# A change to a kernel

A Trainium2 kernel in Tile. Each change is traced through the code before it is run; then its result is given, and at the end why.

## The inputs

From the reference program:

~~~python
D_MODEL = 1024
BATCH = 1
SEQ = 512
DEPTH = 2
HEAD_DIM = 64
D_FF = 2816
ROPE_THETA = 10000.0
NORM_EPS = 1e-6
NEG_INF = -1e30
A_HEADS = 4
A_VDIM = 2 * HEAD_DIM
A_OUT = A_HEADS * A_VDIM
A_QBLOCK = 128
A_SIZES = (2 * A_HEADS * HEAD_DIM, 2 * A_HEADS * HEAD_DIM, A_OUT)
A_COLS = sum(A_SIZES)
B_HEADS = 8
B_DIM = B_HEADS * HEAD_DIM
B_W_RANK = 64
B_A_RANK = 64
B_G_RANK = 128
B_GN_EPS = 64e-5
B_SIZES = (B_DIM, B_DIM, B_DIM, B_W_RANK, B_A_RANK, B_G_RANK)
B_COLS = sum(B_SIZES)
AB_COLS = A_COLS + B_COLS
C_HEADS = 8
C_KV_GROUPS = 2
C_HPG = C_HEADS // C_KV_GROUPS
C_OUT = C_HEADS * HEAD_DIM
C_KVW = C_KV_GROUPS * HEAD_DIM
CMP_BLOCK = 32
CMP_STRIDE = 16
CMP_HIDDEN = 256
SLC_BLOCK = 64
N_SELECT = 16
WINDOW = 512
C_QBLOCK = 64
FORCE_BONUS = 1e4
C_SIZES = (C_OUT, C_KVW, C_KVW, C_KVW, C_KVW, C_KVW, C_KVW, 3 * C_HEADS)
C_COLS = sum(C_SIZES)
D_HEADS = 4
D_QK = 64
D_V = 128
D_OUT = D_HEADS * D_V
D_CHUNK = 64
D_CONV = 4
D_COLS = sum(D_SIZES)
~~~

The reference program's inputs, by name, type and shape:

~~~text
x: float32 [1, 512, 1024]
ffa_norm: float32 [2, 1024]
ffa_gate: float32 [2, 1024, 2816]
ffa_up: float32 [2, 1024, 2816]
ffa_down: float32 [2, 2816, 1024]
mix_norm: float32 [2, 1024]
ffb_norm: float32 [2, 1024]
ffb_gate: float32 [2, 1024, 2816]
ffb_up: float32 [2, 1024, 2816]
ffb_down: float32 [2, 2816, 1024]
ab_w_in: float32 [1, 1024, 3328]
ab_w_out: float32 [1, 1024, 1024]
diff_lam: float32 [1, 4, 64]
diff_subln: float32 [1, 128]
rwkv_mu: float32 [1, 1792]
rwkv_w0: float32 [1, 512]
rwkv_w2: float32 [1, 64, 512]
rwkv_a0: float32 [1, 512]
rwkv_a2: float32 [1, 64, 512]
rwkv_g2: float32 [1, 128, 512]
rwkv_kk: float32 [1, 512]
rwkv_ka: float32 [1, 512]
rwkv_rk: float32 [1, 8, 64]
rwkv_lnw: float32 [1, 512]
rwkv_lnb: float32 [1, 512]
cd_w_in: float32 [1, 1024, 2848]
cd_w_out: float32 [1, 1024, 1024]
nsa_pe_k: float32 [1, 32, 64]
nsa_w1_k: float32 [1, 2048, 256]
nsa_w2_k: float32 [1, 256, 64]
nsa_pe_v: float32 [1, 32, 64]
nsa_w1_v: float32 [1, 2048, 256]
nsa_w2_v: float32 [1, 256, 64]
mlstm_conv_w: float32 [1, 4, 512]
mlstm_conv_b: float32 [1, 512]
mlstm_ig_b: float32 [1, 4]
mlstm_fg_b: float32 [1, 4]
mlstm_norm: float32 [1, 512]
final_norm: float32 [1024]
~~~

## The kernel

This version passes the check below. Parts that the changes do not touch are left out, as marked.

~~~python
import math
from contextlib import ExitStack, contextmanager
import numpy as np
import concourse.bass as bass
import concourse.tile as tile
from concourse import mybir
F32 = mybir.dt.float32
FR = mybir.dt.float32r
BF = mybir.dt.bfloat16
AF = mybir.ActivationFunctionType
ALU = mybir.AluOpType
AX = mybir.AxisListType
P = 128
T = 512
NT = T // P
D = 1024
KD = D // P
DFF = 2816
NF = DFF // P
HF = NF // 2
EPS = 1e-6
NEG = -1e30
LC = 64
NCH = T // LC
EH = math.exp(-0.5)
N_CMP = 31
LEVELS = (2, 4, 8, 16, 32)
def _rope(pos):
    inv = (10000.0 ** (-np.arange(0, 64, 2, dtype=np.float32) / 64)).astype(np.float32)
    ang = np.asarray(pos, np.float32)[:, None] * inv[None, :]
    ang = np.concatenate([ang, ang], axis=-1).astype(np.float32)
    sgn = np.concatenate([-np.ones(32, np.float32), np.ones(32, np.float32)])
    cos, sin = np.cos(ang).T, np.sin(ang).T
    return np.tile(cos, (2, 1)), np.tile(sin, (2, 1)), np.tile(sin * sgn[:, None], (2, 1))
def _pack(parts):
    cols, at = [], {}
    n = 0
    for name, a in parts:
        a = np.asarray(a, np.float32).reshape(P, -1)
        at[name] = (n, a.shape[1])
        n += a.shape[1]
        cols.append(a)
    return np.ascontiguousarray(np.concatenate(cols, axis=1)), at
def _constants():
    p = np.arange(P)
    c128 = np.arange(P)
    s, t = (p % LC)[:, None], np.arange(LC)[None, :]
    main = [
        ("ident", np.eye(P)),
        ("ones", np.ones((P, P))),
        ("causal", np.where(c128[None, :] <= p[:, None], 0.0, NEG)),
        ("causal_t", np.where(p[:, None] <= c128[None, :], 0.0, NEG)),
    ]
    cos, sin, sins = _rope(np.arange(T))
    rope = [("cos", cos), ("sin", sins)]
    rwkv = [
        ("blk", (p[:, None] // LC == c128[None, :] // LC)),
        ("score", np.concatenate([s < t, s <= t], axis=1)),
        ("lower", s > t),
        ("x1", (t % 2 == 1) & (s == t - 1)),
        ("y1", (s % 2 == 1) & (t == s - 1)),
        ("eye2", s == t),
        ("lev", np.stack([(t // b % 2 == 1) & (s // b == t // b - 1) for b in LEVELS], axis=1)),
        ("reset", np.tile((np.arange(T) % LC != 0), (P, 1))),
    ]
    end = 16 * np.arange(N_CMP) + 31
    ccos, csin, _ = _rope(end)
    tok = np.arange(NT)[None, :, None] * P + p[:, None, None]
    valid = np.zeros((P, NT, 32), bool)
    valid[:, :, :N_CMP] = end[None, None, :] <= tok
    nsa = [
        ("ccos", np.concatenate([ccos, np.zeros((P, 1))], axis=1)),
        ("csin", np.concatenate([csin, np.zeros((P, 1))], axis=1)),
        ("cadd", np.where(valid, 0.0, NEG)),
        ("cmul", valid),
        ("sel", np.where(p[:, None] == np.arange(4 * P)[None, :] // P, 1.0, 0.0)),
    ]
    return {"main": _pack(main), "rope": _pack(rope), "rwkv": _pack(rwkv), "nsa": _pack(nsa)}
CONST = _constants()
HALF = (slice(0, 64), slice(64, 128))
LAM0 = 0.8 - 0.6 * math.exp(-0.3 * 0)
H64 = lambda ap: ap.rearrange("p (c t) -> p c t", t=LC)
BUFS = {
    "raw": 3, "wsp": 3, "tmp": 3, "xi": NT, "g": 2, "u": 2, "hhi": HF, "hlo": HF,
    "rkv": 4, "wag": 2, "tr": 6, "tg": 2, "pc": 2, "AR": 2, "Sr0": 2, "Sr1": 2, "X": 3, "Y": 2, "w1": 2, "S": 3, "Sq": 2,
    "bonus": 1, "qk": 2, "sm_m": 4, "sm_e": 2, "smT": 1, "z": 2, "ss": 2, "junk": 1,
    "mqk": 4, "mvt": 2, "og": 4, "mw": 4, "mz": 2, "nq": 4, "nk": 2, "nv": 2, "ce": 2, "cst": 2, "cet": 2, "non": 4, "nz": 2,
    "tn": 2, "junk1": 2, "oc": 2, "om": 2, "oa": 1, "ob": 1,
}
BANKS0 = {"mm": 2, "pi": 2, "pc": 1, "py": 1, "s": 2}
BANKS1 = {"mm": 2, "s": 2, "t": 2, "ov": 1, "ms": 1}
AHEAD = {"inv": 500, "chain": 1000}
ORDER0 = [("in", 0), ("prep", 0), ("in", 1), ("inv", 0), ("din", 0), ("chain", 0), ("in", 2), ("inv", 1), ("attn", 0),
          ("chain", 1), ("din", 1), ("in", 3), ("inv", 2), ("attn", 1), ("chain", 2), ("out", 0),
          ("inv", 3), ("din", 2), ("attn", 2), ("chain", 3), ("out", 1), ("din", 3), ("attn", 3), ("out", 2), ("out", 3)]
class Trunk:
    def __init__(self, ctx, tc, a):
        self.tc, self.nc, self.a = tc, tc.nc, a
        nc = self.nc
        pool = lambda name, bufs, **kw: ctx.enter_context(tc.tile_pool(name=name, bufs=bufs, **kw))
# ... lines 101 to 103 left out
        self.raw = pool("raw", BUFS["raw"])
# ... lines 105 to 110 left out
        main, at = self.load_const(self.cp, "main")
        self.ident, self.ones = main["ident"], main["ones"]
        self.eps = self.cp.tile([P, 1], F32, name="eps")
        nc.vector.memset(self.eps, EPS)
        self.identb = self.cp.tile([P, P], BF, name="identb")
        nc.vector.tensor_copy(self.identb, self.ident)
        self.causal = self.cp.tile([P, P], BF, name="causal")
        nc.vector.tensor_copy(self.causal, main["causal"])
        self.causal_t = main["causal_t"]
    @contextmanager
    def phase(self, name, **banks):
        with self.tc.tile_pool(name=name, bufs=1, reuse_waits="tile") as pool, \
                self.tc.tile_pool(name=name + "_ps", bufs=1, space=bass.MemoryType.PSUM, reuse_waits="tile") as ps:
            self.pool, self.ps, self.banks = pool, ps, banks
            yield pool
    def psum(self, tag="mm"):
        return self.ps.tile([P, T], F32, name="ps", tag="ps_" + tag, bufs=self.banks[tag])
    def temp(self):
        return self.tmp.tile([P, T], F32, name="t", tag="t")
    def tile(self, name, shape=(P, T), dt=F32):
        return self.pool.tile(list(shape), dt, name=name, bufs=BUFS.get(name, 1))
    def log_exp_table(self):
        self.tc.keep_in_program_order(self.nc.scalar.preload_act_table_set("natural_log_exp_and_others"))
    def load_const(self, pool, name):
        arr, at = CONST[name]
        t = pool.tile([P, arr.shape[1]], F32, name=f"c_{name}")
        self.nc.sync.dma_start(t, self.a[f"c_{name}"])
        return {k: t[:, o:o + n] for k, (o, n) in at.items()}, at
    def load_vectors(self):
        nc, a = self.nc, self.a
        rows = [
            ("ffa", a["ffa_norm"].rearrange("l (r p) -> (l r) p", p=P), 16),
            ("mix", a["mix_norm"].rearrange("l (r p) -> (l r) p", p=P), 16),
# ... lines 144 to 147 left out
            ("a0", a["rwkv_a0"][0].rearrange("(r p) -> r p", p=P), 4),
            ("kk", a["rwkv_kk"][0].rearrange("(r p) -> r p", p=P), 4),
            ("ka", a["rwkv_ka"][0].rearrange("(r p) -> r p", p=P), 4),
            ("rk", a["rwkv_rk"][0].rearrange("(r h) p -> r (h p)", h=2), 4),
# ... lines 152 to 167 left out
        self.vecs = self.cp.tile([P, total], F32, name="vecs")
        nc.vector.tensor_copy(self.vecs, p[:, :total])
    def vec(self, name, i):
        c = self.vat[name] + i
        return self.vecs[:, c:c + 1]
    def mm3(self, out, w, x, start, stop):
        mm = self.nc.tensor.matmul
        mm(out, w[0], x[0], start=start, stop=False)
        mm(out, w[0], x[1], start=False, stop=False)
        mm(out, w[1], x[0], start=False, stop=stop)
    def weights(self, srcs, shape):
# ... lines 179 to 181 left out
        raw = self.raw.tile([P, D], F32, name="wraw")
# ... lines 183 to 186 left out
        hi = self.wsp.tile([P, D], FR, name="whi")
        lo = self.wsp.tile([P, D], FR, name="wlo")
# ... lines 189 to 191 left out
    def column_weights(self, w, *cols):
        if len(cols) == 1 and isinstance(cols[0], int):
            cols = ((0, cols[0], P),)
        return self.weights([(o, w[:, c:c + n].rearrange("(k p) c -> p k c", p=P)) for o, c, n in cols], (KD, P))
    def split_x(self, src, k, scale=None):
        nc = self.nc
        hi = self.xwp.tile([P, T], FR, name="xhi", tag="xhi")
        lo = self.xwp.tile([P, T], FR, name="xlo", tag="xlo")
        if scale is None:
            nc.scalar.activation(hi, src, AF.Copy)
            nc.vector.tensor_sub(lo, src, hi.bitcast(F32))
        else:
            nc.scalar.activation(hi, src, AF.Copy, scale=scale)
            nc.vector.scalar_tensor_tensor(lo, src, scale, hi.bitcast(F32), op0=ALU.mult, op1=ALU.subtract)
        return hi, lo
    def set_x(self, k, xt, norm=None):
# ... lines 208 to 217 left out
        if k == KD - 1 and norm is not None:
# ... lines 219 to 222 left out
            self.rstd = self.cp.tile([P, T], F32, name="rstd")
            nc.vector.reciprocal(self.rstd, s)
    def load_x(self, norm):
        nc = self.nc
        with self.phase("start", mm=8):
            self.load_vectors()
            xs = []
            for t in range(NT):
                xi = self.tile("xi", (P, D))
                nc.sync.dma_start(xi, self.a["x"][0, t * P:(t + 1) * P, :])
                xs.append(xi)
            for k in range(KD):
# ... lines 235 to 237 left out
                xt = self.xp.tile([P, T], F32, name="x")
                nc.vector.tensor_copy(xt, p)
                self.set_x(k, xt, norm)
    def ffn(self, wg, wu, wd, norm):
        nc = self.nc
        with self.phase("ffn", mm=8):
            for half in range(2):
                hs = []
                for i in range(HF):
                    ft = half * HF + i
                    ws = [self.column_weights(w, ft * P) for w in (wg, wu)]
                    pg, pu = self.psum(), self.psum()
                    cut = KD - 1 if ft == 0 else KD
                    for k0, k1 in ((0, cut), (cut, KD)):
                        for p, w in zip((pg, pu), ws):
                            for k in range(k0, k1):
                                self.mm3(p, (w[0][:, k], w[1][:, k]), self.xw[k], k == 0, k == KD - 1)
                    g = self.tile("g")
                    nc.vector.tensor_mul(g, pg, self.rstd)
                    nc.scalar.activation(g, g, AF.Silu)
                    u = self.tile("u")
                    nc.vector.tensor_mul(u, pu, self.rstd)
                    nc.vector.tensor_mul(u, u, g)
                    hi, lo = self.tile("hhi", dt=FR), self.tile("hlo", dt=FR)
                    nc.scalar.activation(hi, u, AF.Copy)
                    nc.vector.tensor_sub(lo, u, hi.bitcast(F32))
                    hs.append((hi, lo))
                for dp in range(0, KD, 2):
                    pd = [self.psum(), self.psum()]
                    for i0 in range(0, HF, 4):
                        n = min(4, HF - i0)
                        r0 = (half * HF + i0) * P
                        w = self.weights([(0, wd[r0:r0 + n * P, dp * P:dp * P + 256].rearrange(
                            "(k p) c -> p k c", p=P))], (n, 256))
                        for j, p in enumerate(pd):
                            for i in range(n):
                                self.mm3(p, (w[0][:, i, j * P:j * P + P], w[1][:, i, j * P:j * P + P]), hs[i0 + i],
                                         i0 + i == 0, i0 + i == HF - 1)
                    for j, p in enumerate(pd):
                        x = self.x[dp + j]
                        nc.vector.scalar_tensor_tensor(x, p, 0.5, x, op0=ALU.mult, op1=ALU.add)
                        if half:
                            self.set_x(dp + j, x, norm)
    def project(self, *cols):
        w = self.column_weights(self.w_in, *cols)
        p = self.psum("mm")
        for k in range(KD):
            self.mm3(p, (w[0][:, k], w[1][:, k]), self.xw[k], k == 0, k == KD - 1)
        return p
    def scaled(self, name, *cols, scale=None):
        p = self.project(*cols)
        t = self.tile(name) if name else self.temp()
        if scale is None:
            self.nc.vector.tensor_mul(t, p, self.rstd)
        else:
            self.nc.vector.scalar_tensor_tensor(t, p, scale, self.rstd, op0=ALU.mult, op1=ALU.mult)
        return t
    def out_project(self, w, rows, outs, last, norm):
        nc = self.nc
        os_, ws = [], []
        ohi = self.wsp.tile([P, D], FR, name="whi")
        olo = self.wsp.tile([P, D], FR, name="wlo")
        for i, (r, o) in enumerate(zip(rows, outs)):
            hi, lo = ohi[:, i * T:(i + 1) * T], olo[:, i * T:(i + 1) * T]
            nc.scalar.activation(hi, o, AF.Copy)
            nc.vector.tensor_sub(lo, o, hi.bitcast(F32))
            os_.append((hi, lo))
            ws.append(self.weights([(0, w[r * P:(r + 1) * P, :].rearrange("p (k c) -> p k c", k=KD))], (KD, P)))
        for d in range(KD):
            p = self.psum("mm")
            for i, (ow, w_) in enumerate(zip(os_, ws)):
                self.mm3(p, (w_[0][:, d], w_[1][:, d]), ow, i == 0, i == len(os_) - 1)
            x = self.x[d]
            nc.vector.tensor_add(x, x, p)
            if last:
                self.set_x(d, x, norm)
    def rope(self, t, out_name, temp):
        nc = self.nc
        sw = self.tile(temp) if temp else self.temp()
        for b in range(4):
            nc.sync.dma_start(sw[b * 32:b * 32 + 32, :], t[(b ^ 1) * 32:(b ^ 1) * 32 + 32, :])
        out = self.tile(out_name)
        nc.vector.tensor_mul(sw, sw, self.trig["sin"])
        nc.vector.tensor_mul(out, t, self.trig["cos"])
        nc.vector.tensor_add(out, out, sw)
        return out
    def to_tokens(self, t, out, stream, rows=P):
        nc = self.nc
        p = self.psum(stream)
        for i in range(NT):
            nc.tensor.transpose(p[:, i * rows:(i + 1) * rows], t[:rows, i * P:(i + 1) * P], self.ident[:rows, :rows])
        nc.scalar.activation(out, p[:, :NT * rows].rearrange("p (a b) -> p a b", b=rows), AF.Copy)
        return out
    def to_columns(self, toks, stream):
        p = self.psum(stream)
        for i, t in enumerate(toks):
            self.nc.tensor.transpose(p[:, i * P:(i + 1) * P], t, self.ident)
        return p
    def softmax_rows(self, q, k, i, z):
        nc = self.nc
        n = (i + 1) * P
        s = self.psum("s")
        nc.tensor.matmul(s[:, :n], q[:, i * P:n], k[:, :n], start=True, stop=False)
        nc.tensor.matmul(s[:, i * P:n], self.identb, self.causal, start=False, stop=True)
        m = self.tile("sm_m", (P, 1))
        nc.vector.tensor_reduce(m, s[:, :n], AX.X, ALU.max, negate=True)
        e = self.tile("sm_e")
        nc.scalar.activation(e[:, :n], s[:, :n], AF.Exp, bias=m, accum_out=z)
        return e
    def transpose_rows(self, e, i, stream):
        nc = self.nc
        p = self.psum(stream)
        for j in range(i + 1):
            nc.tensor.transpose(p[:, j * P:(j + 1) * P], e[:, j * P:(j + 1) * P], self.ident)
        t = self.tile("smT", (P, NT, P))
        nc.vector.tensor_copy(t[:, :i + 1, :].rearrange("p a b -> p (a b)"), p[:, :(i + 1) * P])
        return t
    def mix0(self, norm):
        a = self.a
        self.w_in, w_out = a["ab_w_in"][0], a["ab_w_out"][0]
        with self.phase("m0", **BANKS0):
            self.k0, _ = self.load_const(self.pool, "rwkv")
            self.trig, _ = self.load_const(self.pool, "rope")
            R, Dh, ob, oa = {}, {}, {}, {}
            self.diff_lambda()
            low = self.rwkv_low()
            for step, i in ORDER0:
# ... lines 365 to 369 left out
                elif step == "inv":
                    more = self.rwkv_prep(i + 1, R[i + 1], low) if i < 3 else iter(())
                    with self.tc.high_priority(AHEAD["inv"]):
                        for _ in self.rwkv_inverse(R[i]):
# ... lines 374 to 385 left out
    def shifted(self, c0, row, name):
        nc = self.nc
        p = self.project(c0)
        pr = self.tile("pr", (P, T + 1))
        nc.vector.memset(pr[:, 0:1], 0.0)
        nc.vector.tensor_mul(pr[:, 1:], p, self.rstd)
        t = self.temp()
        nc.scalar.activation(t, pr[:, :T], AF.Copy, scale=self.vec("mu", row))
        out = self.tile(name)
        nc.vector.scalar_tensor_tensor(out, pr[:, 1:], self.mu1[:, row:row + 1], t, op0=ALU.mult, op1=ALU.add)
        return out
    def rwkv_low(self):
        nc = self.nc
        self.mu1 = self.tile("mu1", (P, 14))
        m = self.vat["mu"]
        nc.vector.tensor_scalar(self.mu1, self.vecs[:, m:m + 14], -1.0, 1.0, op0=ALU.mult, op1=ALU.add)
        self.gneps = self.tile("gneps", (P, 2))
# ... lines 403 to 409 left out
    def rwkv_in(self, hp):
        return {"in": [self.shifted((3 + i) * T + hp * P, 4 * i + hp, "rkv") for i in range(3)]}
    def rwkv_prep(self, hp, R, low):
        nc = self.nc
        mm = nc.tensor.matmul
# ... lines 415 to 418 left out
        wag = R["wag"] = self.tile("wag", (P, 2, P))
# ... lines 420 to 424 left out
        sig = self.tile("tr")
# ... lines 426 to 428 left out
        av = self.tile("tr")
# ... lines 430 to 432 left out
        s = self.tile("tr")
        nc.vector.tensor_tensor_scan(s, K0["reset"], sig, 0.0, ALU.mult, ALU.add)
        end = H64(s)[:, :, LC - 1:LC]
        pc = R["pc"] = self.tile("pc", (P, NCH))
        nc.scalar.activation(pc, end.rearrange("p c o -> p (c o)"), AF.Exp, scale=-EH)
        d = self.tile("tr")
        nc.vector.tensor_sub(H64(d), H64(s), end.to_broadcast([P, NCH, LC]))
        AR = R["AR"] = self.tile("AR", (P, NCH, P))
        BK = R["BK"] = self.tile("BK", (P, NCH, P))
        e = self.tile("tr")
        nc.scalar.activation(e, d, AF.Exp, scale=-EH)
        nc.vector.tensor_mul(AR[:, :, LC:], H64(r), H64(e))
        nc.vector.tensor_sub(sig, d, sig)
        nc.scalar.activation(sig, sig, AF.Exp, scale=-EH)
        nc.scalar.activation(d, d, AF.Exp, scale=EH)
        sq = self.tile("tr")
        nc.scalar.activation(sq, k, AF.Square, scale=self.vec("kk", hp))
# ... lines 450 to 453 left out
        nc.scalar.activation(sq, sq, AF.Exp, scale=-0.5)
        nc.vector.scalar_tensor_tensor(sq, k, self.vec("kk", hp), sq, op0=ALU.mult, op1=ALU.mult)
# ... lines 456 to 467 left out
        bonus = R["bonus"] = self.tile("bonus")
        nc.vector.tensor_mul(bonus, p, v)
    def rwkv_inverse(self, R):
        nc = self.nc
        mm = nc.tensor.matmul
        K0 = self.k0
        AR, BK = R["AR"], R["BK"]
# ... lines 475 to 477 left out
        for j, h in enumerate(HALF):
            Sa.append(self.tile(f"Sa{j}", square))
            Sr.append(self.tile(f"Sr{j}", square))
# ... lines 481 to 492 left out
        A = self.tile("A", square)
        nc.vector.tensor_mul(A, H64(p), bc(K0["lower"]))
        X, Y = self.tile("X", square), self.tile("Y", square)
# ... lines 496 to 500 left out
        def products(lhs, rhs):
            p = self.psum("pi")
            for c in range(NCH):
                for h in HALF:
                    mm(p[h, c * LC:(c + 1) * LC], lhs[h, c, :], rhs[h, c, :], start=True, stop=True)
            return H64(p)
        for li, b in enumerate(LEVELS):
            yield
            p = products(A, X)
            W = self.tile("W", square)
            nc.vector.tensor_mul(W, p, bc(K0["lev"][:, li * LC:(li + 1) * LC]))
            p = products(Y, W)
            X2 = self.tile("X", square)
            nc.vector.tensor_add(X2, X, p)
            if b < LEVELS[-1]:
                p = products(W, Y)
                Y2 = self.tile("Y", square)
                nc.vector.tensor_add(Y2, Y, p)
                Y = Y2
            X = X2
        R["X"] = X
    def rwkv_chain(self, hp, R, low):
        nc = self.nc
        mm = nc.tensor.matmul
# ... lines 525 to 528 left out
        BT = self.tile("BT", (P, NCH, P))
# ... lines 530 to 534 left out
        UV = self.tile("UV", (P, NCH, P))
        vs = self.tile("tg").rearrange("p (m o t) -> p m o t", o=2, t=LC)
# ... lines 537 to 539 left out
        for w_, src in ((0, v), (1, vs.rearrange("p m o t -> p (m o t)"))):
# ... lines 541 to 552 left out
        BV = self.tile("BV")
        nc.scalar.activation(BV, p, AF.Copy)
        py = self.psum("py")
        S = S2 = None
        for c in range(NCH):
            w1 = BV[:, c * LC:(c + 1) * LC]
            if S is not None:
# ... lines 560 to 562 left out
                w2 = self.tile("w1", (P, LC))
# ... lines 564 to 570 left out
            if c < NCH - 1:
# ... lines 572 to 574 left out
                S2 = self.tile("S", (P, LC))
# ... lines 576 to 578 left out
                else:
                    sd = self.tile("Sq", (P, LC))
# ... lines 581 to 586 left out
            S = S2
        y, q = self.tile("tg"), self.tile("tg")
# ... lines 589 to 596 left out
        nc.scalar.activation(q, q, AF.Exp, scale=-0.5)
# ... lines 598 to 601 left out
        out = self.tile("ob")
        nc.vector.tensor_mul(out, p, y)
        return out
    def diff_lambda(self):
        nc, a = self.nc, self.a
        lm = self.temp()[:, :256].rearrange("p (j d) -> p j d", d=64)
        nc.sync.dma_start(lm, a["diff_lam"].rearrange("o j d -> o (j d)").to_broadcast([P, 256]).rearrange(
            "p (j d) -> p j d", d=64))
        ls = self.tile("ls", (P, 2))
# ... lines 611 to 613 left out
        self.nlam = self.tile("nlam", (P, 1))
        nc.vector.tensor_sub(self.nlam, ls[:, 1:2], ls[:, 0:1])
        nc.vector.tensor_scalar(self.nlam, self.nlam, -LAM0, None, op0=ALU.add)
        self.sub8 = self.tile("sub8", (P, 1))
        nc.vector.tensor_scalar(self.sub8, self.vec("subln", 0), 1.0 - LAM0, None, op0=ALU.mult)
    def diff_in(self, h):
        q = self.rope(self.scaled(None, h * P, scale=0.125), "qk", None)
        k = self.rope(self.scaled(None, T + h * P), "qk", None)
        v = self.to_tokens(self.scaled(None, 2 * T + h * P), self.tile("vtok", (P, NT, P)), "s")
        return q, k, v
    def diff_attend(self, q, k, v):
        nc = self.nc
        mm = nc.tensor.matmul
        on = self.tile("on", (P, NT, P))
        for i in range(NT):
            n = (i + 1) * P
            z = self.tile("z", (P, 2))
            e0, e1 = [self.softmax_rows(q[h], k[h], i, z[:, c:c + 1]) for c, h in enumerate(HALF)]
            nc.vector.reciprocal(z, z)
            z0, z1 = z[:, 0:1], z[:, 1:2]
            nc.vector.tensor_mul(z1, z1, self.nlam)
            nc.vector.tensor_scalar(e0[:, :n], e0[:, :n], z0, None, op0=ALU.mult)
            nc.vector.scalar_tensor_tensor(e0[:, :n], e1[:, :n], z1, e0[:, :n], op0=ALU.mult, op1=ALU.add)
            et = self.transpose_rows(e0, i, "s")
            po = self.psum("s")
            for j in range(i + 1):
                mm(po[:, :P], et[:, j, :], v[:, j, :], start=j == 0, stop=j == i)
            ss = self.tile("ss", (P, 1))
            junk = self.tile("junk", (P, P))
            nc.scalar.activation(junk, po[:, :P], AF.Square, accum_out=ss)
            nc.scalar.activation(ss, ss, AF.Ln, bias=self.eps, scale=1.0 / P)
            nc.scalar.activation(ss, ss, AF.Exp, scale=-0.5)
            nc.vector.tensor_scalar(on[:, i, :], po[:, :P], ss, None, op0=ALU.mult)
        p = self.to_columns([on[:, i, :] for i in range(NT)], "s")
        out = self.tile("oa")
        nc.vector.tensor_scalar(out, p, self.sub8, None, op0=ALU.mult)
        return out
    def mix1(self, norm):
        a = self.a
        self.w_in, w_out = a["cd_w_in"][0], a["cd_w_out"][0]
        with self.phase("m1", **BANKS1):
            self.k1, _ = self.load_const(self.pool, "nsa")
            self.trig, _ = self.load_const(self.pool, "rope")
            gates = self.mix1_gates()
            N = self.nsa_in()
            self.log_exp_table()
            oc = self.nsa(N, gates)
            qk = self.mlstm_in()
            og = self.mlstm_out_gates()
            self.log_exp_table()
            om = [self.mlstm_head(h, gates, qk, self.mlstm_values(h), og[h]) for h in range(2)]
            self.out_project(w_out, (4, 5), om, False, norm)
            om = [self.mlstm_head(h, gates, qk, self.mlstm_values(h), og[h]) for h in range(2, 4)]
            self.out_project(w_out, (6, 7), om, False, norm)
            for i in (0, 2):
                self.out_project(w_out, (i, i + 1), [o() for o in oc[i:i + 2]], i == 2, norm)
    def mix1_gates(self):
        nc, a = self.nc, self.a
        g = self.scaled("gates", (0, 1280, 24), (32, 2328, 4), (64, 2332, 4))
        bias = self.tile("gbias", (P, 1))
        nc.sync.dma_start(bias[32:36, :], a["mlstm_ig_b"].rearrange("o h -> h o"))
        nc.sync.dma_start(bias[64:68, :], a["mlstm_fg_b"].rearrange("o h -> h o"))
        nc.scalar.activation(g[:24, :], g[:24, :], AF.Sigmoid)
        gt = self.to_tokens(g, self.tile("gt", (P, NT, 24)), "s", rows=24)
        li, lf = self.temp()[:4, :], self.temp()[:4, :]
        y, b = self.tile("tn")[:4, :], self.tile("tn")[:4, :]
        m = self.tile("fm", (4, T))
        nc.vector.tensor_scalar(li, g[32:36, :], bias[32:36, :], None, op0=ALU.add)
        nc.vector.tensor_scalar(y, g[64:68, :], bias[64:68, :], None, op0=ALU.add)
        nc.scalar.activation(lf, y, AF.Abs)
        nc.scalar.activation(lf, lf, AF.Exp, scale=-1.0)
        nc.scalar.activation(lf, lf, AF.Ln, bias=1.0)
        nc.vector.scalar_tensor_tensor(lf, y, 0.0, lf, op0=ALU.min, op1=ALU.subtract)
        nc.vector.memset(y, 1.0)
        nc.vector.tensor_tensor_scan(b, y, lf, 0.0, ALU.mult, ALU.add)
        nc.vector.tensor_sub(li, li, b)
        nc.vector.tensor_tensor_scan(m, li, li, 0.0, ALU.max, ALU.max)
        nc.vector.tensor_add(b, b, m)
        ccol = self.to_tokens(li, self.tile("ccol", (P, NT, 4)), "s", rows=4)
        mcol = self.to_tokens(b, self.tile("mcol", (P, NT, 4)), "s", rows=4)
        nc.scalar.activation(mcol, mcol, AF.Exp, scale=-1.0)
        return gt, m, ccol, mcol
    def mlstm_in(self):
        nc = self.nc
        qk = []
        for i in range(4):
            p = self.project(1304 + i * P)
            pr = self.tile("cpr", (P, T + 3))
            nc.vector.memset(pr[:, :3], 0.0)
            nc.vector.tensor_mul(pr[:, 3:], p, self.rstd)
            t = self.tile("mqk")
            nc.scalar.activation(t, pr[:, :T], AF.Identity, scale=self.vec("cw", i), bias=self.vec("cb", i))
            for j in range(1, 4):
                nc.vector.scalar_tensor_tensor(t, pr[:, j:j + T], self.vec("cw", 4 * j + i), t, op0=ALU.mult, op1=ALU.add)
            qk.append(t)
        for t in qk:
            nc.scalar.activation(t, t, AF.Silu)
        return qk
    def mlstm_out_gates(self):
        og = []
        for h in range(4):
            og.append(self.scaled("og", 2336 + h * P))
        for t in og:
            self.nc.scalar.activation(t, t, AF.Sigmoid)
        return og
    def mlstm_values(self, h):
        v = self.scaled("tv", 1816 + h * P)
        vt = self.tile("mvt", (P, NT, P + 1))
        self.nc.vector.memset(vt[:, :, P:], 1.0)
        self.to_tokens(v, vt[:, :, :P], "ms")
        return vt
    def mlstm_head(self, h, gates, qk, vt, og):
        nc = self.nc
        mm = nc.tensor.matmul
        _, m, ccol, mcol = gates
        rows = HALF[h % 2]
        q, k = qk[h // 2][rows], qk[2 + h // 2][rows]
        p = self.psum("ms")
        mm(p, self.k1["sel"][:4, h * P:(h + 1) * P], m, start=True, stop=True)
        pm = self.tile("pm")
        nc.scalar.activation(pm, p, AF.Copy)
        dm = self.tile("dm")
        nc.vector.tensor_sub(dm.rearrange("p (a b) -> p a b", b=P), pm.rearrange("p (a b) -> p a b", b=P),
                             self.causal_t[:, None, :].to_broadcast([P, NT, P]))
        ws = []
        for r in range(NT):
            s0 = r * P
            w = self.tile("mw")
            c = ccol[:, r, h:h + 1]
            nc.scalar.activation(w[:, s0:s0 + P], dm[:, s0:s0 + P], AF.Exp, bias=c, scale=-1.0)
            if r < NT - 1:
                nc.scalar.activation(w[:, s0 + P:], pm[:, s0 + P:], AF.Exp, bias=c, scale=-1.0)
            p = self.psum("ms")
            mm(p[:, s0:], k[:, s0:s0 + P], q[:, s0:], start=True, stop=True)
            nc.vector.scalar_tensor_tensor(w[:, s0:], p[:, s0:], 0.125, w[:, s0:], op0=ALU.mult, op1=ALU.mult)
            ws.append(w)
        hn = self.tile("hn", (P, NT, P))
        z = self.tile("mz", (P, 2, NT))
        for s in range(NT):
            p = self.psum("ms")
            for r in range(s + 1):
                mm(p[:, :P + 1], ws[r][:, s * P:(s + 1) * P], vt[:, r, :], start=r == 0, stop=r == s)
            zs = z[:, 0, s:s + 1]
            nc.scalar.activation(zs, p[:, P:P + 1], AF.Abs)
            nc.vector.tensor_max(zs, zs, mcol[:, s, h:h + 1])
            nc.vector.reciprocal(zs, zs)
            nc.vector.tensor_scalar(hn[:, s, :], p[:, :P], zs, None, op0=ALU.mult)
            junk = self.tile("junk", (P, P))
            nc.scalar.activation(junk, hn[:, s, :], AF.Square, accum_out=z[:, 1, s:s + 1])
        nc.scalar.activation(z[:, 1, :], z[:, 1, :], AF.Ln, bias=self.eps, scale=1.0 / P)
        nc.scalar.activation(z[:, 1, :], z[:, 1, :], AF.Exp, scale=-0.5)
        nc.vector.tensor_mul(hn, hn, z[:, 1, :][:, :, None].to_broadcast([P, NT, P]))
        p = self.to_columns([hn[:, s, :] for s in range(NT)], "ms")
        out = self.tile("om")
        nc.vector.scalar_tensor_tensor(out, p, self.vec("mn", h), og, op0=ALU.mult, op1=ALU.mult)
        return out
    def compress(self, zt, side):
        nc, a = self.nc, self.a
        z2 = self.tile("z2", (P, 2, T))
        nc.scalar.activation(z2[:64, 0, :], zt[:64, :], AF.Copy)
        nc.sync.dma_start(z2[64:, 0, :T - 1], zt[:64, 1:])
        nc.sync.dma_start(z2[:64, 1, :], zt[64:, :])
        nc.scalar.activation(z2[64:, 1, :T - 1], zt[64:, 1:], AF.Copy)
        pe = self.tile("pe", (P, 16))
        pr = self.tile("pe_raw", (16, P))
        nc.sync.dma_start(pr, a[f"nsa_pe_{side}"][0].rearrange("(m o) d -> m (o d)", o=2))
        p = self.psum("s")
        nc.tensor.transpose(p[:, :16], pr, self.ident[:16, :16])
        nc.vector.tensor_copy(pe, p[:, :16])
        zs = self.tile("zs", (P, 16, 2, N_CMP))
        for m in range(16):
            nc.vector.tensor_scalar(zs[:, m], z2[:, :, 2 * m:2 * m + 16 * (N_CMP - 1) + 1:16], pe[:, m:m + 1], None, op0=ALU.add)
        w1 = a[f"nsa_w1_{side}"][0].rearrange("(m p) c -> p m c", p=P)
        ph = [self.psum("mm"), self.psum("mm")]
        for m0 in range(0, 16, 4):
            raw = self.raw.tile([P, D], F32, name="wraw")
            rv = raw.rearrange("p (k c) -> p k c", k=4)
            nc.sync.dma_start(rv, w1[:, m0:m0 + 4, :])
            for m in range(4):
                for i in range(2):
                    nc.tensor.matmul(ph[i][:, :2 * N_CMP], rv[:, m, i * P:(i + 1) * P],
                                     zs[:, m0 + m].rearrange("p g n -> p (g n)"), start=m0 + m == 0, stop=m0 + m == 15)
        hid = self.tile("hid", (P, 2, 2 * N_CMP))
        for i in range(2):
            nc.scalar.activation(hid[:, i, :], ph[i][:, :2 * N_CMP], AF.Gelu_apprx_tanh)
        return hid
    def nsa_in(self):
        nc, a = self.nc, self.a
        mm = nc.tensor.matmul
        kc, vc = [self.scaled("tn", 512 + i * P) for i in range(2)]
        w2 = self.tile("w2", (P, 2, 3, 64))
        nc.sync.dma_start(w2[:, :, 0, :], a["nsa_w2_k"][0].rearrange("(i p) d -> p i d", p=P))
        nc.sync.dma_start(w2[:, :, 2, :], a["nsa_w2_v"][0].rearrange("(i p) d -> p i d", p=P))
        nc.vector.tensor_scalar(w2[:, :, 1, :32], w2[:, :, 0, 32:], -1.0, None, op0=ALU.mult)
        nc.vector.tensor_copy(w2[:, :, 1, 32:], w2[:, :, 0, :32])
        hid = self.compress(kc, "k")
        p = self.psum("s")
        for w_ in range(2):
            for g in range(2):
                for i in range(2):
                    mm(p[64 * g:64 * g + 64, w_ * 32:w_ * 32 + N_CMP], w2[:, i, w_, :], hid[:, i, g * N_CMP:(g + 1) * N_CMP],
                       start=i == 0, stop=i == 1)
        kcmp = self.tile("kcmp", (P, 2, N_CMP))
        nc.vector.tensor_mul(kcmp[:, 0, :], p[:, :N_CMP], self.k1["ccos"][:, :N_CMP])
        nc.vector.tensor_mul(kcmp[:, 1, :], p[:, 32:32 + N_CMP], self.k1["csin"][:, :N_CMP])
        nc.vector.tensor_add(kcmp[:, 0, :], kcmp[:, 0, :], kcmp[:, 1, :])
        hid = self.compress(vc, "v")
        p = self.psum("s")
        for h in range(4):
            for g in range(2):
                for i in range(2):
                    mm(p[32 * h:32 * h + N_CMP, g * 64:g * 64 + 64], hid[:, i, g * N_CMP:(g + 1) * N_CMP], w2[:, i, 2, :],
                       start=i == 0, stop=i == 1, tile_position=(0, 32 * h))
        vcmp = self.tile("vcmp", (P, 2, 4, 64))
        nc.vector.memset(vcmp, 0.0)
        for h in range(4):
            r = slice(32 * h, 32 * h + N_CMP)
            nc.scalar.activation(vcmp[r, :, h, :], p[r, :P].rearrange("p (g e) -> p g e", g=2), AF.Copy)
        ks, kw = [self.rope(self.scaled("tn", c), "nk", "tn") for c in (768, 1024)]
        vs, vw = [self.to_tokens(self.scaled("tn", c), self.tile("nv", (P, NT, P)), "s") for c in (896, 1152)]
        q = [self.rope(self.scaled("tn", (0, 64 * h, 64), (64, 256 + 64 * h, 64), scale=0.125), "nq", "tn") for h in range(4)]
        return q, kcmp, vcmp, ks, vs, kw, vw
    def nsa(self, N, gates):
        nc = self.nc
        mm = nc.tensor.matmul
        q, kcmp, vcmp, ks, vs, kw, vw = N
        gt = gates[0]
        toks = []
        for i in range(NT):
            cols = slice(i * P, (i + 1) * P)
            gi = gt[:, i, :].rearrange("p (h b) -> p h b", b=3)
            e = self.tile("ce", (P, 8, 32))
            ev = e[:, :, :N_CMP]
            bc = lambda t, n=8: t[:, i * 32:i * 32 + N_CMP][:, None, :].to_broadcast([P, n, N_CMP])
            for g in range(2):
                p = self.psum("s")
                p3 = p[:, :P].rearrange("p (h n) -> p h n", n=32)
                for h in range(4):
                    mm(p3[:, h, :N_CMP], q[h][HALF[g], cols], kcmp[HALF[g], 0, :], start=True, stop=True)
                nc.vector.tensor_add(ev[:, 4 * g:4 * g + 4], p3[:, :, :N_CMP], bc(self.k1["cadd"], 4))
            st = self.tile("cst", (P, 2, 8))
            nc.vector.tensor_reduce(st[:, 0, :], ev, AX.X, ALU.max)
            nc.vector.tensor_sub(ev, ev, st[:, 0, :][:, :, None].to_broadcast([P, 8, N_CMP]))
            nc.scalar.activation(ev, ev, AF.Exp)
            nc.vector.tensor_reduce(st[:, 1, :], ev, AX.X, ALU.add)
            nc.vector.reciprocal(st[:, 1, :], st[:, 1, :])
            nc.vector.tensor_mul(st[:, 1, :], st[:, 1, :], gi[:, :, 0])
            nc.vector.tensor_mul(ev, ev, bc(self.k1["cmul"]))
            nc.vector.tensor_mul(ev, ev, st[:, 1, :][:, :, None].to_broadcast([P, 8, N_CMP]))
            nc.vector.memset(e[:, :, N_CMP:], 0.0)
            p = self.psum("t")
            for g in range(2):
                nc.tensor.transpose(p[:, g * P:(g + 1) * P], e[:, 4 * g:4 * g + 4, :].rearrange("p h n -> p (h n)"), self.ident)
            et = self.tile("cet", (P, 2, P))
            nc.scalar.activation(et.rearrange("p g q -> p (g q)"), p[:, :256], AF.Copy)
            po = self.psum("t")
            for g in range(2):
                mm(po[:, g * 256:(g + 1) * 256], et[:, g, :], vcmp[:, g].rearrange("p h e -> p (h e)"), start=True, stop=True)
            on = self.tile("non")
            nc.scalar.activation(on, po, AF.Copy)
            for b, (kk, vv) in enumerate(((ks, vs), (kw, vw))):
                z = self.tile("nz", (P, 8))
                po = self.psum("ov")
                for h in range(4):
                    for g in range(2):
                        hh = 4 * g + h
                        e = self.softmax_rows(q[h][HALF[g]], kk[HALF[g]], i, z[:, hh:hh + 1])
                        et = self.transpose_rows(e, i, "t")
                        for j in range(i + 1):
                            mm(po[:, hh * 64:hh * 64 + 64], et[:, j, :], vv[:, j, g * 64:g * 64 + 64], start=j == 0, stop=j == i)
                nc.vector.reciprocal(z, z)
                nc.vector.tensor_mul(z, z, gi[:, :, b + 1])
                t = self.tile("tn")
                nc.vector.tensor_mul(t.rearrange("p (h e) -> p h e", e=64), po.rearrange("p (h e) -> p h e", e=64),
                                     z[:, :, None].to_broadcast([P, 8, 64]))
                nc.vector.tensor_add(on, on, t)
            toks.append(on)
        def column_tile(k):
            p = self.to_columns([on[:, k * P:(k + 1) * P] for on in toks], "t")
            out = self.tile("oc")
            self.nc.scalar.activation(out, p, AF.Copy)
            return out
        return [lambda k=k: column_tile(k) for k in range(4)]
    def finish(self, out):
        nc, a = self.nc, self.a
        with self.phase("end", mm=8):
            w = self.tile("fw", (P, D))
            nc.sync.dma_start(w, a["final_norm"].rearrange("(o d) -> o d", o=1).to_broadcast([P, D]))
            xs = [self.tile("xi", (P, D)) for _ in range(NT)]
            for k in range(KD):
                p = self.psum()
                for t in range(NT):
                    nc.tensor.transpose(p[:, t * P:(t + 1) * P], self.x[k][:, t * P:(t + 1) * P], self.ident)
                for t in range(NT):
                    cols = slice(k * P, (k + 1) * P)
                    nc.vector.tensor_mul(xs[t][:, cols], p[:, t * P:(t + 1) * P], w[:, cols])
            p = self.psum()
            for t in range(NT):
                nc.tensor.matmul(p[:, t:t + 1], self.acc[:, t * P:(t + 1) * P], self.ones[:, :1], start=True, stop=True)
            r = self.tile("fr", (P, NT))
            nc.scalar.activation(r, p[:, :NT], AF.Sqrt, bias=self.eps, scale=1.0 / D)
            nc.vector.reciprocal(r, r)
            for t in range(NT):
                if t % 2:
                    nc.scalar.activation(xs[t], xs[t], AF.Copy, scale=r[:, t:t + 1])
                else:
                    nc.vector.tensor_scalar(xs[t], xs[t], r[:, t:t + 1], None, op0=ALU.mult)
                nc.sync.dma_start(out[0, t * P:(t + 1) * P, :], xs[t])
def tile_trunk(tc, a, out):
    with ExitStack() as ctx:
        tr = Trunk(ctx, tc, a)
        norm = lambda name, layer: (lambda k: tr.vec(name, KD * layer + k))
        tr.load_x(norm("ffa", 0))
        for layer in range(2):
            tr.ffn(a["ffa_gate"][layer], a["ffa_up"][layer], a["ffa_down"][layer], norm("mix", layer))
            (tr.mix0, tr.mix1)[layer](norm("ffb", layer))
            tr.ffn(a["ffb_gate"][layer], a["ffb_up"][layer], a["ffb_down"][layer], norm("ffa", 1) if layer == 0 else None)
        tr.finish(out)
_INS = ['x', 'ffa_norm', 'ffa_gate', 'ffa_up', 'ffa_down', 'mix_norm', 'ffb_norm', 'ffb_gate', 'ffb_up', 'ffb_down',
# ... lines 933 to 936 left out
_OUTS = [((1, 512, 1024), 'float32')]
def kernel(**inputs):
# ... lines 939 to 941 left out
    from concourse.bass_utils import run_bass_kernel_spmd as _run
    nc = _bacc.Bacc("TRN2", target_bir_lowering=False, num_devices=1)
    arrays, aps = {}, {}
    given = {name: np.ascontiguousarray(inputs[name]) for name in _INS}
    given.update({f"c_{name}": arr for name, (arr, _) in CONST.items()})
    for name, a in given.items():
        arrays[f"in_{name}_dram"] = a
        aps[name] = nc.dram_tensor(f"in_{name}_dram", a.shape, _mybir.dt.from_np(a.dtype), kind="ExternalInput").ap()
    (shape, dtype), = _OUTS
    out = nc.dram_tensor("out_0_dram", shape, _mybir.dt.from_np(np.dtype(dtype)), kind="ExternalOutput").ap()
# ... lines 952 to 956 left out
~~~

## The check

Each version is built for the chip and then run in the instruction-level simulator with its race detector on. The run must end, and the outputs must be finite and agree with the reference within bounds. A version can fail by a data race, a semaphore race, a deadlock, NaN or inf, wrong values, a read of memory that it has not written, or a refusal by the build. The simulator fills memory that was never written with NaN and refuses most reads of bytes that still belong to an earlier tile. Tile gives a tile its slot at its first write; tiles of one tag take their slots in the order in which the code first writes them, while other ready work may be reordered; a deadlock over slots is found when the kernel is built.

## Change 1, to the kernel above

~~~diff
--- before.py
+++ after.py
@@ -73,7 +73,6 @@
         ("csin", np.concatenate([csin, np.zeros((P, 1))], axis=1)),
         ("cadd", np.where(valid, 0.0, NEG)),
         ("cmul", valid),
-        ("sel", np.where(p[:, None] == np.arange(4 * P)[None, :] // P, 1.0, 0.0)),
     ]
     return {"main": _pack(main), "rope": _pack(rope), "rwkv": _pack(rwkv), "nsa": _pack(nsa)}
 CONST = _constants()
@@ -84,8 +83,8 @@
     "raw": 3, "wsp": 3, "tmp": 3, "xi": NT, "g": 2, "u": 2, "hhi": HF, "hlo": HF,
     "rkv": 4, "wag": 2, "tr": 6, "tg": 2, "pc": 2, "AR": 2, "Sr0": 2, "Sr1": 2, "X": 3, "Y": 2, "w1": 2, "S": 3, "Sq": 2,
     "bonus": 1, "qk": 2, "sm_m": 4, "sm_e": 2, "smT": 1, "z": 2, "ss": 2, "junk": 1,
-    "mqk": 4, "mvt": 2, "og": 4, "mw": 4, "mz": 2, "nq": 4, "nk": 2, "nv": 2, "ce": 2, "cst": 2, "cet": 2, "non": 4, "nz": 2,
-    "tn": 2, "junk1": 2, "oc": 2, "om": 2, "oa": 1, "ob": 1,
+    "mqk": 4, "og": 4, "mw": 4, "mz": 2, "nq": 4, "nk": 2, "nv": 2, "ce": 2, "cst": 2, "cet": 2, "non": 4, "nz": 2,
+    "kvc": 2, "om": 4, "mvt": 3, "junk1": 2, "oc": 1, "oa": 1, "ob": 1,
 }
 BANKS0 = {"mm": 2, "pi": 2, "pc": 1, "py": 1, "s": 2}
 BANKS1 = {"mm": 2, "s": 2, "t": 2, "ov": 1, "ms": 1}
@@ -661,10 +660,10 @@
             qk = self.mlstm_in()
             og = self.mlstm_out_gates()
             self.log_exp_table()
-            om = [self.mlstm_head(h, gates, qk, self.mlstm_values(h), og[h]) for h in range(2)]
-            self.out_project(w_out, (4, 5), om, False, norm)
-            om = [self.mlstm_head(h, gates, qk, self.mlstm_values(h), og[h]) for h in range(2, 4)]
-            self.out_project(w_out, (6, 7), om, False, norm)
+            vt = [self.mlstm_values(h) for h in range(4)]
+            om = [self.mlstm_head(h, gates, qk, vt[h], og[h]) for h in range(4)]
+            for i in (0, 2):
+                self.out_project(w_out, (4 + i, 5 + i), om[i:i + 2], False, norm)
             for i in (0, 2):
                 self.out_project(w_out, (i, i + 1), [o() for o in oc[i:i + 2]], i == 2, norm)
     def mix1_gates(self):
@@ -676,7 +675,7 @@
         nc.scalar.activation(g[:24, :], g[:24, :], AF.Sigmoid)
         gt = self.to_tokens(g, self.tile("gt", (P, NT, 24)), "s", rows=24)
         li, lf = self.temp()[:4, :], self.temp()[:4, :]
-        y, b = self.tile("tn")[:4, :], self.tile("tn")[:4, :]
+        y, b = self.tile("pm")[:4, :], self.tile("dm")[:4, :]
         m = self.tile("fm", (4, T))
         nc.vector.tensor_scalar(li, g[32:36, :], bias[32:36, :], None, op0=ALU.add)
         nc.vector.tensor_scalar(y, g[64:68, :], bias[64:68, :], None, op0=ALU.add)
@@ -717,7 +716,7 @@
             self.nc.scalar.activation(t, t, AF.Sigmoid)
         return og
     def mlstm_values(self, h):
-        v = self.scaled("tv", 1816 + h * P)
+        v = self.scaled(None, 1816 + h * P)
         vt = self.tile("mvt", (P, NT, P + 1))
         self.nc.vector.memset(vt[:, :, P:], 1.0)
         self.to_tokens(v, vt[:, :, :P], "ms")
@@ -729,7 +728,7 @@
         rows = HALF[h % 2]
         q, k = qk[h // 2][rows], qk[2 + h // 2][rows]
         p = self.psum("ms")
-        mm(p, self.k1["sel"][:4, h * P:(h + 1) * P], m, start=True, stop=True)
+        mm(p, self.ident[:4, h:h + 1].to_broadcast([4, P]), m, start=True, stop=True)
         pm = self.tile("pm")
         nc.scalar.activation(pm, p, AF.Copy)
         dm = self.tile("dm")
@@ -784,7 +783,7 @@
         for m in range(16):
             nc.vector.tensor_scalar(zs[:, m], z2[:, :, 2 * m:2 * m + 16 * (N_CMP - 1) + 1:16], pe[:, m:m + 1], None, op0=ALU.add)
         w1 = a[f"nsa_w1_{side}"][0].rearrange("(m p) c -> p m c", p=P)
-        ph = [self.psum("mm"), self.psum("mm")]
+        ph = [self.psum("t"), self.psum("t")]
         for m0 in range(0, 16, 4):
             raw = self.raw.tile([P, D], F32, name="wraw")
             rv = raw.rearrange("p (k c) -> p k c", k=4)
@@ -800,7 +799,10 @@
     def nsa_in(self):
         nc, a = self.nc, self.a
         mm = nc.tensor.matmul
-        kc, vc = [self.scaled("tn", 512 + i * P) for i in range(2)]
+        ks, kw = [self.rope(self.scaled(None, c), "nk", None) for c in (768, 1024)]
+        vs, vw = [self.to_tokens(self.scaled(None, c), self.tile("nv", (P, NT, P)), "s") for c in (896, 1152)]
+        q = [self.rope(self.scaled(None, (0, 64 * h, 64), (64, 256 + 64 * h, 64), scale=0.125), "nq", None) for h in range(4)]
+        kc, vc = [self.scaled("kvc", 512 + i * P) for i in range(2)]
         w2 = self.tile("w2", (P, 2, 3, 64))
         nc.sync.dma_start(w2[:, :, 0, :], a["nsa_w2_k"][0].rearrange("(i p) d -> p i d", p=P))
         nc.sync.dma_start(w2[:, :, 2, :], a["nsa_w2_v"][0].rearrange("(i p) d -> p i d", p=P))
@@ -829,19 +831,34 @@
         for h in range(4):
             r = slice(32 * h, 32 * h + N_CMP)
             nc.scalar.activation(vcmp[r, :, h, :], p[r, :P].rearrange("p (g e) -> p g e", g=2), AF.Copy)
-        ks, kw = [self.rope(self.scaled("tn", c), "nk", "tn") for c in (768, 1024)]
-        vs, vw = [self.to_tokens(self.scaled("tn", c), self.tile("nv", (P, NT, P)), "s") for c in (896, 1152)]
-        q = [self.rope(self.scaled("tn", (0, 64 * h, 64), (64, 256 + 64 * h, 64), scale=0.125), "nq", "tn") for h in range(4)]
         return q, kcmp, vcmp, ks, vs, kw, vw
     def nsa(self, N, gates):
         nc = self.nc
         mm = nc.tensor.matmul
         q, kcmp, vcmp, ks, vs, kw, vw = N
         gt = gates[0]
-        toks = []
-        for i in range(NT):
+        toks = [None] * NT
+        for i in reversed(range(NT)):
             cols = slice(i * P, (i + 1) * P)
             gi = gt[:, i, :].rearrange("p (h b) -> p h b", b=3)
+            on = toks[i] = self.tile("non")
+            for b, (kk, vv) in enumerate(((ks, vs), (kw, vw))):
+                z = self.tile("nz", (P, 8))
+                po = self.psum("ov")
+                for h in range(4):
+                    for g in range(2):
+                        hh = 4 * g + h
+                        e = self.softmax_rows(q[h][HALF[g]], kk[HALF[g]], i, z[:, hh:hh + 1])
+                        et = self.transpose_rows(e, i, "t")
+                        for j in range(i + 1):
+                            mm(po[:, hh * 64:hh * 64 + 64], et[:, j, :], vv[:, j, g * 64:g * 64 + 64], start=j == 0, stop=j == i)
+                nc.vector.reciprocal(z, z)
+                nc.vector.tensor_mul(z, z, gi[:, :, b + 1])
+                t = self.tile("no") if b else on
+                nc.vector.tensor_mul(t.rearrange("p (h e) -> p h e", e=64), po.rearrange("p (h e) -> p h e", e=64),
+                                     z[:, :, None].to_broadcast([P, 8, 64]))
+                if b:
+                    nc.vector.tensor_add(on, on, t)
             e = self.tile("ce", (P, 8, 32))
             ev = e[:, :, :N_CMP]
             bc = lambda t, n=8: t[:, i * 32:i * 32 + N_CMP][:, None, :].to_broadcast([P, n, N_CMP])
@@ -869,25 +886,7 @@
             po = self.psum("t")
             for g in range(2):
                 mm(po[:, g * 256:(g + 1) * 256], et[:, g, :], vcmp[:, g].rearrange("p h e -> p (h e)"), start=True, stop=True)
-            on = self.tile("non")
-            nc.scalar.activation(on, po, AF.Copy)
-            for b, (kk, vv) in enumerate(((ks, vs), (kw, vw))):
-                z = self.tile("nz", (P, 8))
-                po = self.psum("ov")
-                for h in range(4):
-                    for g in range(2):
-                        hh = 4 * g + h
-                        e = self.softmax_rows(q[h][HALF[g]], kk[HALF[g]], i, z[:, hh:hh + 1])
-                        et = self.transpose_rows(e, i, "t")
-                        for j in range(i + 1):
-                            mm(po[:, hh * 64:hh * 64 + 64], et[:, j, :], vv[:, j, g * 64:g * 64 + 64], start=j == 0, stop=j == i)
-                nc.vector.reciprocal(z, z)
-                nc.vector.tensor_mul(z, z, gi[:, :, b + 1])
-                t = self.tile("tn")
-                nc.vector.tensor_mul(t.rearrange("p (h e) -> p h e", e=64), po.rearrange("p (h e) -> p h e", e=64),
-                                     z[:, :, None].to_broadcast([P, 8, 64]))
-                nc.vector.tensor_add(on, on, t)
-            toks.append(on)
+            nc.vector.tensor_add(on, on, po)
         def column_tile(k):
             p = self.to_columns([on[:, k * P:(k + 1) * P] for on in toks], "t")
             out = self.tile("oc")
~~~

### Trace

1. Hunks in order.
   - `_constants`: the "sel" entry leaves the nsa constant tile (4·128 columns).
   - `BUFS`: "tn" goes; "kvc": 2 is new; "om" 2 to 4; "mvt" 2 to 3; "oc" 2 to 1.
   - `mix1`: four `mlstm_values` calls now precede four `mlstm_head` calls, and the (4,5) and (6,7) projections follow all heads.
   - `mix1_gates`: `y, b` move from "tn" to "pm" and "dm".
   - `mlstm_values`: `v` moves from tag "tv" to the shared temp pool.
   - `mlstm_head`: the stationary operand becomes a broadcast `ident` column.
   - `compress`: `ph` moves from bank tag "mm" to "t".
   - `nsa_in`: the ks, kw, vs, vw and q work moves to the front and uses temps; `kc, vc` use "kvc".
   - `nsa`: row blocks run in reverse, the selected and window branches come before the compressed branch, a new tag "no" appears, and the final add reads PSUM.

2. "sel" removal. Its only printed reader was `self.k1["sel"][:4, ...]`, now replaced. `load_const` builds views from the same table, so the offsets of ccos, csin, cadd and cmul stay consistent; "sel" was last anyway.

3. New stationary operand: `self.ident[:4, h:h + 1].to_broadcast([4, P])`. It is [4, 128] with free step 0, and `m` is [4, 512]. The output is [128, 512], one bank. Each output row is the sum over k of ident[k,h]·m[k,t] = m[h,t]. The old sel[k, h*P+j] was 1 exactly where k = h, so the value is the same. Both operands start at partition 0. A zero step on the free dimension lies inside the element-step form of an operand; dim 0 still steps one row. Value-wise this closes.

4. `y, b = self.tile("pm")[:4, :], self.tile("dm")[:4, :]`. Each tag has 1 slot and shape (P, T). First writes: `y` by `tensor_scalar`, `b` by the scan. Last reads: the scan for y, `to_tokens(b, ...)` for b. Nothing in head 0's pm or dm is needed by these, so both release before head 0 writes. Closed.

5. `nsa_in` with temps. `self.rope(self.scaled(None, c), "nk", None)` takes two temps, t and sw, out of "tmp": 3. The sequence per call is t written, sw filled by four DMAs from t, then products. Two slots suffice and the third allows overlap. `diff_in` uses the identical two-temp form. "kvc" has two tiles in 2 slots, kc and vc, neither waiting on a third. Closed. The gates' li and lf temps are read by `to_tokens` and `tensor_add` in `mix1_gates`, all before in code, so they release without help from `nsa_in`.

6. `ph = [self.psum("t"), self.psum("t")]` with "t": 2. Within `compress` no other "t" tile is opened; the pe transpose uses "s". Both are read by the Gelu activations at the end, then freed for the second call and for `transpose_rows`. Each `ph[i]` is its own bank, so the interleaved accumulation groups do not clear each other's written bits. Closed.

7. `nsa`, trip i = 3: `on = toks[3] = self.tile("non")`. For b = 0, `t` is `on` and `tensor_mul` writes all 512 columns (8 by 64), so the first write covers the tile. For b = 1, `t` is "no" (1 slot), then `tensor_add(on, on, t)`. Afterwards `nc.vector.tensor_add(on, on, po)` adds the compressed branch: one PSUM input, one SBUF input, fp32, which the Trainium skill's PSUM page permits (at most one tensor input from PSUM). Trip i = 0 uses the fourth of "non": 4. `toks` is indexed by i, so `column_tile` reads the blocks in the original order. The sum of three terms is unchanged apart from rounding. `gi` is defined above its new first use, and `z` is scaled before its read. Closed.

8. "oc": 1. `[o() for o in oc[i:i + 2]]` opens two tiles of a one-slot tag before `out_project` reads either. Does oc 1 wait on something behind it? Its copy waits for the release of oc 0, whose readers are `nc.scalar.activation(hi, o, AF.Copy)` and `tensor_sub(lo, ...)` for i = 0. Those write `ohi` and `olo` in "whi"/"wlo" slots, which come before the weights of that call and do not need oc 1. The pending oc 1 holds one of two "t" banks, which blocks nothing in that chain. Ready work may move ahead, so the slot frees. No cycle here.

9. `mlstm_values`, tag "mvt": 3, with four tiles. `vt = [self.mlstm_values(h) for h in range(4)]` makes vt0 to vt3 before any head. First write of each: `self.nc.vector.memset(vt[:, :, P:], 1.0)`. vt0, vt1 and vt2 take the three slots. vt3's memset waits for vt0 to be released. The readers of vt0 are in head 0: `mm(p[:, :P + 1], ws[r][:, s * P:(s + 1) * P], vt[:, r, :], ...)`, for s = 0..3. Can head 0 run while vt3 waits?

10. Head 0 needs "ms" banks: `p = self.psum("ms")` for the m broadcast, for each r, for each s and for `to_columns`. `BANKS1` gives "ms": 1. The code order of first writes in "ms" is: values 0, values 1, values 2, values 3 (inside `to_tokens(v, vt[:, :, :P], "ms")`), then head 0's tiles. Tiles of one tag are first written in that order, so head 0's first "ms" tile comes after that of values 3.

11. Tracing the slot: values 2's bank is transposed into, copied by `nc.scalar.activation(out, ...)` into vt2, and freed. Values 3's transposes need only `v` (temp) and the bank, so they run and take the single bank. The bank's release needs the activation that reads `p` and writes vt3. That write needs vt3's slot, which needs vt0 released, which needs head 0's four accumulation rounds, which need the "ms" bank. The circle is: ms bank (values 3) → vt3 slot → vt0 release → head 0 → ms bank.

12. Is there an escape? If values 3's transposes are held back, head 0's "ms" tile still may not be written before them, so the circle stays. Moving other ready work cannot open it: head 0's very first product, the m broadcast into "ms", is already behind. The passing version made at most two vt tiles per two heads with "mvt": 2, in the order value, head, value, head, so its second set released naturally. With four slots, vt3 would not have waited. At three the count is one short.

13. Remaining places. "om": 4 holds all four head outputs until the projections; no wait. "tv" replaced by a temp: v0 to v3 are each released by their transposes; v3's transposes are not blocked. Printed per-partition SBUF growth is small: +4 KiB kvc, +4 KiB om, about +2 KiB mvt, +2 KiB no, against −4 KiB tn, −2 KiB tv, −2 KiB sel, −2 KiB oc, about 2 KiB net. The full total cannot be formed, since parts of `__init__` are left out.

14. Weighing: one firm fault stands, the cycle between the three "mvt" slots and the single "ms" bank. It does not depend on timing and follows from tag order alone, so it should be met while the kernel is built, before any simulated value exists. No other place showed a fault; an unseen space limit is the only rival. The forecast is a deadlock over slots at build.

Verdict before the run: it deadlocks (chance of passing: 4 in 100).

### Result

The version deadlocked.

~~~text
DeadlockException: Deadlock detected!
Tile mvt_13963 (needed by I-13964, InstMemset from kernel.py::721) is waiting for a slot of tag 'mvt' (without tag= or offset=, a tile's tag is its name) of pool 'm1' (bufs=3); all of that tag's slots are held by mvt_13840, mvt_13881, mvt_13922.
Tile wraw_14381 (needed by I-14382, InstDMACopy from kernel.py::185) is waiting for a slot of tag 'wraw' (without tag= or offset=, a tile's tag is its name) of pool 'raw' (bufs=3); all of that tag's slots are held by wraw_14291, wraw_14299, wraw_14373.
Tile oc_14463 (needed by I-14464, InstActivation from kernel.py::893) is waiting for a slot of tag 'oc' (without tag= or offset=, a tile's tag is its name) of pool 'm1' (bufs=1); all of that tag's slots are held by oc_14456.
Tile ps_13971 (needed by I-13972, InstMatmult from kernel.py::731) is waiting for a slot of tag 'ps_ms' of pool 'm1_ps' (bufs=1); all of that tag's slots are held by ps_13965.
Tile ps_14554 (needed by I-14555, InstMatmult from kernel.py::333) is waiting for a slot of tag 'ps_t' of pool 'm1_ps' (bufs=2); all of that tag's slots are held by ps_14458, ps_14547.
If the tiles on a line above must be live at the same time, raise bufs= for their tag or give some of them another tag.
  line 951, in kernel: with _tile.TileContext(nc) as tc:
~~~

## Why change 1 failed

Another version passed the same check. Against the failing version:

~~~diff
--- before.py
+++ after.py
@@ -305,7 +305,7 @@
         for d in range(KD):
             p = self.psum("mm")
             for i, (ow, w_) in enumerate(zip(os_, ws)):
-                self.mm3(p, (w_[0][:, d], w_[1][:, d]), ow, i == 0, i == len(os_) - 1)
+                self.mm3(p, (w_[0][:, d], w_[1][:, d]), ow, i == 0, i == len(rows) - 1)
             x = self.x[d]
             nc.vector.tensor_add(x, x, p)
             if last:
@@ -660,12 +660,16 @@
             qk = self.mlstm_in()
             og = self.mlstm_out_gates()
             self.log_exp_table()
-            vt = [self.mlstm_values(h) for h in range(4)]
-            om = [self.mlstm_head(h, gates, qk, vt[h], og[h]) for h in range(4)]
+            vt = [self.mlstm_values(h) for h in range(2)]
+            om = []
+            for h in range(4):
+                om.append(self.mlstm_head(h, gates, qk, vt[h], og[h]))
+                if h < 2:
+                    vt.append(self.mlstm_values(h + 2))
             for i in (0, 2):
                 self.out_project(w_out, (4 + i, 5 + i), om[i:i + 2], False, norm)
             for i in (0, 2):
-                self.out_project(w_out, (i, i + 1), [o() for o in oc[i:i + 2]], i == 2, norm)
+                self.out_project(w_out, (i, i + 1), (o() for o in oc[i:i + 2]), i == 2, norm)
     def mix1_gates(self):
         nc, a = self.nc, self.a
         g = self.scaled("gates", (0, 1280, 24), (32, 2328, 4), (64, 2332, 4))
~~~

The message's `mvt` and `ps_ms` lines form the cycle. `vt = [self.mlstm_values(h) for h in range(4)]` opens four tiles on `"mvt": 3`. The first three hold the slots (mvt_13840, mvt_13881, mvt_13922), so `memset(vt[:, :, P:], 1.0)`, I-13964, waits for the fourth, mvt_13963. The first slot frees only when head 0 has read `vt[0]`.

`"ms": 1` gives one bank, and `to_tokens(v, vt[:, :, :P], "ms")` of the fourth call comes before every `ms` tile of the heads. Its tile ps_13965 holds the bank until its copy into the waiting tile. Head 0's first product, I-13972, needs ps_13971 and cannot get that bank.

The deciding rule is the check's: tiles of one tag are first written in code order. The `wraw`, `oc` and `ps_t` lines are likely backlog: the projections need the heads' outputs.

The repair calls `mlstm_values` for two heads, then appends `self.mlstm_values(h + 2)` after heads 0 and 1. The fourth set then follows head 0, which has released `vt[0]`. This cures the cycle. The kernel before the change built each set inside its head's call, so `"mvt": 2` sufficed there.

On a chip. The build stops while the instructions are being ordered, so no program exists and nothing reaches a chip.

The trace in hindsight. The forecast was right. Steps 9 to 11 decided it: three slots against four sets, one `ms` bank, and head 0 ordered behind the fourth set's transposes. The message confirms each link: mvt_13963 waiting, ps_13965 holding, I-13972 waiting.

One detail of step 5 is false: `nc.vector.tensor_add(b, b, m)` reads neither `li` nor `lf`; `lf` is last read by the scan that writes `b`, and `li` by `to_tokens`. Both reads still come before `nsa_in` in the code, so the step's conclusion is unchanged. Step 5 rests on `"tmp": 3` feeding a pool whose line is left out. Step 8's doubt about `"oc": 1` is not settled: the message lists oc_14463 waiting on oc_14456, likely as a consequence, since the projections stood behind the heads. The passing version hands over `(o() for o in oc[i:i + 2])`, so the list form with one slot was not run free of the cycle. Step 14's unseen space limit did not appear before the deadlock.

To carry over. When producer calls are hoisted ahead of their consumers, count the tiles opened before the first release against the tag's slots, then check whether a producer waiting for a slot holds a bank that the releasing consumer must take later under the same tag.
